# A change to a kernel

A Trainium2 kernel in raw Bass. Each change is traced through the code before it is run; then its result is given, and at the end why.

## The inputs

From the reference program:

~~~python
D_MODEL = 1024
BATCH = 1
SEQ = 1024
DEPTH = 1
DEC_BATCH = 8
DEC_SEQ = 1
PAST_LEN = 512
PAGE_SIZE = 128
D_MIX = D_MODEL
D_GROUP = D_MIX // 4
HEAD_DIM = D_GROUP // 4
H_FOX = D_GROUP // HEAD_DIM
H_NSA = D_GROUP // HEAD_DIM
G_NSA = 2
H_MEM = D_GROUP // HEAD_DIM
D_FOX = H_FOX * HEAD_DIM
D_NSA = H_NSA * HEAD_DIM
D_POOL = D_GROUP
D_MEMX = H_MEM * HEAD_DIM
KV_NSA = G_NSA * HEAD_DIM
POOL_WINDOWS = (2, 4, 8, 16)
N_POOL_GROUPS = len(POOL_WINDOWS)
POOL_GW = D_POOL // N_POOL_GROUPS
POOL_BUF = max(POOL_WINDOWS) - 1
N_MEM = 256
NSA_BLOCK = 64
NSA_TOPN = 16
NSA_WINDOW = 512
NSA_CMP_HID = 256
Q_BLOCK = 128
FGT_BIAS_MEAN = 3.0
RMS_EPS = 1e-6
NEG_INF = -1e30
FORCE_SCORE = 1e4
D_IN = 3 * D_FOX + H_FOX + D_NSA + 6 * KV_NSA + 3 * H_NSA + D_POOL + D_MEMX + D_MIX
kernel_name = "hymba_fox_nsa_pool_decoder_step"
F32 = jnp.float32
_drawn_inputs = setup_inputs
def setup_inputs(seed: int = 0) -> dict:
    key = jax.random.key(seed)
    k = jax.random.split(key, 24)
    n_pages = PAST_LEN // PAGE_SIZE
    n_used = DEC_BATCH * n_pages
    n_phys = n_used + max(1, n_used // 4)
    w_buf = min(NSA_WINDOW, PAST_LEN)
    def nrm(kk, shape, s=1.0):
        return s * jax.random.normal(kk, shape, F32)
    return {
        "x_prompt": nrm(k[0], (BATCH, SEQ, D_MODEL)),
        "x_sample": nrm(k[1], (DEC_BATCH, DEC_SEQ, D_MODEL)),
        "cache_fox_kv": nrm(k[2], (DEPTH, n_phys, PAGE_SIZE, 2, H_FOX, HEAD_DIM)),
        "cache_fox_lf": jax.nn.log_sigmoid(FGT_BIAS_MEAN + nrm(k[3], (DEPTH, n_phys, PAGE_SIZE, H_FOX))),
        "cache_nsa_kv": nrm(k[4], (DEPTH, n_phys, PAGE_SIZE, 4, G_NSA, HEAD_DIM)),
        "state_nsa_win": nrm(k[5], (DEPTH, DEC_BATCH, w_buf, 2, G_NSA, HEAD_DIM)),
        "state_pool": nrm(k[6], (DEPTH, DEC_BATCH, POOL_BUF, D_POOL)),
        "cache_mem_kv": nrm(k[7], (DEPTH, DEC_BATCH, N_MEM, 2, H_MEM, HEAD_DIM)),
        "page_table": jax.random.permutation(k[8], n_phys)[:n_used].reshape(DEC_BATCH, n_pages).astype(jnp.int32),
        "mem_prompt": nrm(k[9], (BATCH, N_MEM, D_MODEL)),
        "norm_g": 1.0 + nrm(k[10], (DEPTH, D_MODEL), 0.05),
        "w_in": nrm(k[11], (DEPTH, D_MODEL, D_IN), D_MODEL ** -0.5),
        "b_fgt": FGT_BIAS_MEAN + nrm(k[12], (DEPTH, H_FOX), 0.5),
        "nsa_pe": nrm(k[13], (DEPTH, 2, NSA_BLOCK, HEAD_DIM), 0.1),
        "nsa_w1": nrm(k[14], (DEPTH, 2, NSA_BLOCK * HEAD_DIM, NSA_CMP_HID), (NSA_BLOCK * HEAD_DIM) ** -0.5),
        "nsa_w2": nrm(k[15], (DEPTH, 2, NSA_CMP_HID, HEAD_DIM), (NSA_CMP_HID / 2.0) ** -0.5),
        "pool_w": nrm(k[16], (DEPTH, N_POOL_GROUPS, POOL_GW, POOL_GW), POOL_GW ** -0.5),
        "pool_scale": 1.0 + nrm(k[17], (DEPTH, D_POOL), 0.1),
        "w_mem_kv": nrm(k[18], (DEPTH, D_MODEL, 2 * D_MEMX), D_MODEL ** -0.5),
        "w_out": nrm(k[19], (DEPTH, D_MIX, D_MODEL), D_MIX ** -0.5),
        "final_g": 1.0 + nrm(k[20], (D_MODEL,), 0.05),
    }
def setup_inputs(seed=0):
    import zlib
    import numpy as np
    out = dict(_drawn_inputs(seed))
    spreads = {}
    factors = {'cache_fox_lf': 4.847, 'nsa_pe': 4.883}
    for name, (base, spread) in spreads.items():
        noise = np.random.default_rng([zlib.crc32(name.encode()), seed]).standard_normal(out[name].shape)
        drawn = base * np.exp(spread * noise) if base else spread * noise
        out[name] = jnp.asarray(drawn.astype(out[name].dtype))
    for name, factor in factors.items():
        out[name] = (out[name] * factor).astype(out[name].dtype)
    return out
~~~

## The kernel

This version passes the check below. Parts that the changes do not touch are left out, as marked.

~~~python
from contextlib import ExitStack
import concourse.bass as bass
from concourse import mybir
F32 = mybir.dt.float32
F32R = mybir.dt.float32r
BF16 = mybir.dt.bfloat16
I32 = mybir.dt.int32
ALU = mybir.AluOpType
ACT = mybir.ActivationFunctionType
AX = mybir.AxisListType
P = 128
D = 1024
KC = D // P
T = 1024
NB = 8
TT = T + NB
NQ = T // P
H = 4
DH = 64
SCALE = DH ** -0.5
NEG = -1e30
EPS = 1e-6
PAST = 512
NPG = PAST // P
NMEM = 256
WIN_T = 512 // P
CH = TT // 3
BLK = 64
NCB = T // BLK
SCB = PAST // BLK
SLOPES = [2.0 ** (-8.0 * (h + 1) / H) for h in range(H)]
POOLW = (2, 4, 8, 16)
R_PROMPT = 2 * NCB
R_ALL = R_PROMPT + 2 * NB * SCB
NJ = BLK // 2
C_FOXQ, C_FOXK, C_FOXV, C_F = 0, 256, 512, 768
C_NSAQ, C_NSAKV, C_G, C_POOL, C_MEMQ, C_Z = 772, 1028, 1796, 1808, 2064, 2320
TILES = [("memk", 0, 0), ("memk", 1, 128), ("memv", 0, 256), ("memv", 1, 384),
# ... lines 39 to 47 left out
AT = {(w, j): m for m, (w, j, _) in enumerate(TILES)}
DVE_TAKES = [sum(1 for w, _, _ in TILES[:m] if w not in ("z", "gate")) for m in range(NT + 1)]
VSI = {("foxv", 0): 0, ("foxv", 1): 1, ("kc", 0): 2, ("vc", 0): 3, ("vs", 0): 4, ("vw", 0): 5,
       ("pool", 0): 6, ("pool", 1): 7}
KNI = {"foxk": 0, "ks": 4, "kw": 6}
QNI = {"foxq": 0, "nsaq": 4, "memq": 8}
O_SLOT = [0, 2, 3, 1]
def attention_units():
    order = [7, 0, 6, 1, 5, 2, 4, 3]
    mem = [("mem", hp, i, 0, 2 * NMEM // P) for i in range(NQ) for hp in range(H // 2)]
    fox = [("fox", h, i, 0, i + 1) for i in order for h in range(H)]
    sel = [("sel", h, i, 0, i + 1) for i2 in range(0, NQ, 2) for h in range(H) for i in order[i2:i2 + 2]]
    win = [("win", h, i, max(0, i - WIN_T), min(i, WIN_T) + 1) for i2 in range(0, NQ, 2)
           for h in range(H) for i in order[i2:i2 + 2]]
    both = [u for a, b in zip(sel, win) for u in (a, b)]
    return mem, fox, both
MEM_U, FOX_U, NSA_U = attention_units()
UNITS = MEM_U + FOX_U + NSA_U
# ... lines 66 to 84 left out
         ("pool_map", 0), ("project", 24), ("sample_new", 0), ("project", 25), ("pool_map", 1), ("sample_keys", 0),
         ("sample_values", 0), ("mix", 0)]
PHASE = [(0, len(MEM_U)), (len(MEM_U), len(MEM_U) + len(FOX_U)), (len(MEM_U) + len(FOX_U), len(UNITS))]
ZK = AT["z", 3]
KEY_JOBS = [[range(10 * i + a, 10 * i + b) for a, b in ((0, 4), (4, 7), (7, 10))] for i in range(4)]
def ahead(u):
    return 4 if UNITS[u][0] == "mem" else 2
def score_bank(u):
    return u % 4 if ahead(u) == 4 else 2 * (u % 2)
def prob_slot(u):
    return u % 4 * 512 if ahead(u) == 4 else u % 2 * 1024
def even(g):
    return (g + 1) // 2
def odd(g):
    return g // 2
def build(nc, x_p, x_s, c_fox, c_lf, c_nsa, st_win, st_pool, c_mem, ptab, mem_p, norm_g, w_in, b_f, pe_, w1,
# ... lines 101 to 103 left out
    with ExitStack() as ctx:
        def sb(name, shape, dt=F32):
            return ctx.enter_context(nc.sbuf_tensor(name, shape, dt))
        def sem(name):
            return ctx.enter_context(nc.semaphore(name))
# ... lines 109 to 114 left out
        AUG = sb("AUG", [P, 8, TT])
        XT = sb("XT", [P, TT])
        NAT = sb("NAT", [P, NQ * 512])
        VW = sb("VW", [P, NQ * P])
        KW = sb("KW", [P, 4 * P])
        PP = sb("PP", [P, 4 * 1024])
        OB = sb("OB", [P, 4096 + NJ * (R_ALL + 1)])
        ident = sb("ident", [P, P])
# ... lines 123 to 130 left out
        stat = sb("stat", [P, 64])
# ... lines 132 to 164 left out
        woh = HH[:, 0:KC * D].rearrange("p (k t) -> p k t", k=KC)
        wol = HL[:, 0:KC * D].rearrange("p (k t) -> p k t", k=KC)
        mth, mtl = hh[:, :, T - NMEM:T], hl[:, :, T - NMEM:T]
        TH = WH[:, :, :, :].rearrange("p s k c -> p (s k c)")
        TL = WL[:, :, :, :].rearrange("p s k c -> p (s k c)")
        nat = NAT[:, :].rearrange("p (t c) -> p t c", t=NQ)
# ... lines 171 to 176 stand in the diff
        gbc = OB[:, 6144:7168]
        def pair_slot(q):
            if q < 16:
                where = PP[:, q * 256:(q + 1) * 256]
            elif 20 <= q < 28:
                where = NAT[:, (q - 20) * 512 + 256:(q - 19) * 512]
            else:
                where = VW[:, q % 4 * 256:(q % 4 + 1) * 256]
            return where.rearrange("p (a c) -> p a c", a=2)
        w1s = PP[:, :].rearrange("p (s j e) -> p s j e", s=2, j=8)
        HS = KW[:, 0:2 * R_ALL].rearrange("p (a r) -> p a r", a=2)
# ... lines 188 to 193 stand in the diff
            return PS[:, b0:b0 + 2, :].rearrange("p a c -> p (a c)")[:, 0:blocks * P]
        G2 = NAT[:, 0:2048].rearrange("p (s c) -> p s c", s=2)
# ... lines 196 to 234 left out
        s_eva = sem("s_eva")
# ... lines 236 to 240 left out
        s_S = sem("s_S")
        s_nm = sem("s_nm")
        s_P = sem("s_P")
        s_pT = sem("s_pT")
# ... lines 245 to 250 stand in the diff
        s_pb = sem("s_pb")
        s_v = sem("s_v")
# ... lines 253 to 256 left out
        s_aug = sem("s_aug")
# ... lines 258 to 280 left out
        s_g = sem("s_g")
# ... lines 282 to 322 left out
        X = OB[:, OT0:OT0 + PAST + 1]
# ... lines 324 to 337 left out
        def _(pe):
            mm, tr = nc.tensor.matmul, nc.tensor.transpose
# ... lines 340 to 371 left out
            def project(m):
# ... lines 373 to 375 left out
                if m >= 2:
                    pe.wait_ge(s_eva, m - 1)
# ... lines 378 to 398 left out
            def taken(m):
                pe.wait_ge(s_eva, m + 1)
                pe.wait_ge(s_evd, DVE_TAKES[m + 1])
            def natural(m):
                what = TILES[m][0]
                taken(m)
                halves = {"memk": ((0,), (1,)), "memv": ((0,), (1,)), "kw": ((4, 5), (6, 7))}.get(
                    what, (range(4), range(4, 8)))
# ... lines 407 to 414 stand in the diff
                        else:
                            last = tr(out[:, n * P:(n + 1) * P], XT[:, t * P:(t + 1) * P], ident[:, :])
                    last.then_inc(s_TA if side == 0 else s_TD, 1)
            def scores(u):
                what, h, i, k0, nk = UNITS[u]
                if u >= ahead(u):
                    pe.wait_ge(s_P, u - ahead(u) + 1)
# ... lines 422 to 429 stand in the diff
                slot = {"fox": 4 + h, "sel": 4 + h // 2, "win": 6 + h // 2}[what]
                masks = {nk - 1: m_diag}
# ... lines 432 to 442 left out
            def transpose_p(u):
                nk = UNITS[u][4]
                pe.wait_ge(s_P, u + 1)
# ... lines 446 to 453 left out
            def weigh_v(u):
                what, h, i, k0, nk = UNITS[u]
                if even(G0[u + 1]):
                    pe.wait_ge(s_cD, even(G0[u + 1]))
                if odd(G0[u + 1]):
# ... lines 459 to 472 stand in the diff
                         "win": vw[:, t, (h // 2) * DH:(h // 2 + 1) * DH]}[what]
                    last = mm(bk(6 + u % 2)[:, 0:DH],
                              PP[:, 2048 + prob_slot(u) + b * P:2048 + prob_slot(u) + (b + 1) * P], v,
                              start=(b == 0), stop=(b == nk - 1))
                last.then_inc(s_pv, 1)
            def attend(u0, u1):
                pe.wait_ge(s_fA, nA[0])
                pe.wait_ge(s_fD, nD[0])
                n = ahead(u0)
                for u in range(u0, u0 + n):
                    scores(u)
                for u in range(u0, u1):
                    transpose_p(u)
                    if u > u0:
                        weigh_v(u - 1)
                    if u + n < u1:
                        scores(u + n)
                weigh_v(u1 - 1)
                pe.wait_ge(s_on, u1)
                if even(G0[u1]):
                    pe.wait_ge(s_cD, even(G0[u1]))
                if odd(G0[u1]):
                    pe.wait_ge(s_cA, odd(G0[u1]))
# ... lines 496 to 505 left out
            def compress(kind):
                out = job_d()
                tr(out[:, 0:NJ], pes[:, kind, :], ident[64:96, 64:96]).then_inc(s_TD, 1)
# ... lines 509 to 552 left out
            def forget_t():
                pe.wait_ge(s_lf, 1)
                for half in range(2):
                    out = job_d()
                    for t in range(4):
# ... lines 558 to 564 stand in the diff
                for i in range(NQ):
                    for h in range(H):
                        last = mm(out[:, (4 * i + h) * NCB:(4 * i + h + 1) * NCB],
                                  AUG[0:DH + 2, h, i * P:(i + 1) * P], KCa[:, h // 2, :], start=True, stop=True)
# ... lines 569 to 585 left out
            def pool_last(j):
                taken(21 + j)
                out = job_d()
                tr(out[0:15, 0:P], PP[:, j * 1056 + T:j * 1056 + T + 15], ident[:, :]).then_inc(s_TD, 1)
# ... lines 590 to 666 left out
            def sample_values():
# ... lines 668 to 676 left out
                tr(out[0:NB * SCB, P:P + 32], XC[0:32, 16:16 + NB * SCB], ident[0:32, 0:32]).then_inc(s_TD, 1)
# ... lines 678 to 706 left out
            def values_new():
# ... lines 708 to 710 left out
                mm(PS[32:64, 6, 0:P], PTc[:, :], VCs[:, :], start=False, stop=True)
                mm(PS[64:96, 6, 0:P], PTn[:, 64:96], VNEW[:, 5 * P:6 * P], start=True, stop=True).then_inc(s_vn, 1)
            def values_turn():
                pe.wait_ge(s_vt, 1)
                mm(bk(7)[0:DH, 0:96], OACC[:, :], SELM[:, :], start=True, stop=True).then_inc(s_vo, 1)
# ... lines 716 to 722 stand in the diff
            def mix():
                jobs_taken()
# ... lines 725 to 727 left out
                pe.wait_ge(s_wol, KC)
# ... lines 729 to 747 left out
            for step, n in STEPS:
                if step == "item":
                    if n == 0:
                        pe.wait_ge(s_pc, 1)
# ... lines 752 to 762 left out
                elif step == "attend":
                    if n == 0:
                        taken(6)
# ... lines 766 to 772 stand in the diff
                        attend(len(MEM_U) + len(FOX_U), len(UNITS))
                elif step == "gates":
# ... lines 775 to 802 left out
        def _(act):
            act1 = nc.scalar.activation
            nA, own = [0], [0]
            def link(ins):
                own[0] += 1
                ins.then_inc(s_a, 1)
                act.wait_ge(s_a, own[0])
# ... lines 810 to 815 left out
            def copy(out, in_, scale=None):
                if scale is None:
                    return act1(out, in_, ACT.Copy)
                return act1(out, in_, ACT.Copy, scale=scale)
            def square(i):
# ... lines 821 to 823 left out
                if j == 0:
                    act.wait_ge(s_pc, 1)
# ... lines 826 to 830 left out
            def hi(i):
# ... lines 832 to 834 left out
                dst = mth[:, :, i * P:(i + 1) * P] if i < 2 else hh[:, :, (i - 2) * P:(i - 2) * P + rows]
                copy(dst, src).then_inc(s_hi, 1)
            def take(m):
# ... lines 838 to 841 left out
                news = PS[0:DH, 3 * s + 2, CH - NB:CH]
                cut = lambda ap: ap.rearrange("p (c t) -> p c t", c=3)
                if what == "gate":
                    act.wait_ge(s_TD, mark["natural", 3][1])
                    copy(cut(XT[0:16, :]), PS[0:16, 3 * s:3 * s + 3, 0:CH]).then_inc(s_eva, 1)
# ... lines 847 to 853 stand in the diff
                        act.wait_ge(s_TD, 3)
# ... lines 855 to 861 stand in the diff
                    copy(cut(AUG[0:DH, slot, :]), src).then_inc(s_eva, 1)
                else:
                    copy(VS[0:DH, VSI[what, j], :], news)
                    if what == "pool":
                        copy(cut(PP[0:DH, j * 1056 + 15:j * 1056 + 15 + TT]), src).then_inc(s_eva, 1)
                    else:
                        xt_free(act, m)
                        copy(cut(XT[0:DH, :]), src).then_inc(s_eva, 1)
            def take_chunk(m, c):
# ... lines 871 to 874 left out
                act1(AUG[:, TILES[m][1], c * CH:(c + 1) * CH], bk(1 + c)[:, 0:CH],
                     ACT.Silu).then_inc(s_eva if c == 2 else s_zt, 1)
            def natural(m):
                what, j, _ = TILES[m]
                out = job()
                nat_free(act, m)
# ... lines 881 to 886 stand in the diff
                    if u < u1:
                        act.wait_ge(s_nm, u + 1)
                        if u >= n:
                            act.wait_ge(s_pT, G0[u - n + 1])
                        c, nk, k = prob_slot(u), UNITS[u][4], u % 8
                        if UNITS[u][0] == "mem":
# ... lines 893 to 899 stand in the diff
                            act1(PP[:, c:c + nk * P], flat(score_bank(u), nk), ACT.Exp, bias=stat[:, k:k + 1],
                                 accum_out=stat[:, 16 + k:17 + k]).then_inc(s_P, 1)
                    v = u - n + 1
                    if v >= u0:
                        for g in range(G0[v], G0[v + 1]):
                            if g % 2:
                                act.wait_ge(s_pT, g + 1)
                                if v >= n:
                                    act.wait_ge(s_pv, v - n + 1)
                                c = 4 * (g - G0[v])
# ... lines 910 to 915 stand in the diff
            const(bfb[:, :], b_f.partition_broadcast(P))
            const(pes[:, :, :], pe_[0].rearrange("k (j r) d -> j k (r d)", r=2))
# ... lines 918 to 922 left out
            for step, n in STEPS:
# ... lines 924 to 938 left out
                elif step == "gates":
                    act.wait_ge(s_fgv, 1)
                    act1(fga[:, :, 0:H], fga[:, :, 0:H], ACT.Exp, scale=-1.0)
                    act1(fga[:, :, H:16], FG[:, :, H:16], ACT.Exp, scale=-1.0).then_inc(s_fga, 1)
                    act.wait_ge(s_fga, 1)
                    act1(fga[:, :, 0:H], fga[:, :, 0:H], ACT.Ln, bias=1.0).then_inc(s_fga, 1)
                elif step == "compress":
                    act.wait_ge(s_eva, AT["vc" if n else "kc", 0] + 1)
# ... lines 947 to 962 left out
                elif step == "cmp_scores":
                    act.wait_ge(s_cmv, 1)
                    act1(PP[:, 0:512], PP[:, 0:512], ACT.Exp).then_inc(s_cma, 1)
# ... lines 966 to 997 left out
                elif step == "sample_values":
# ... lines 999 to 1009 left out
                    for j in range(KC):
                        act.wait_ge(s_wo[j % 4], 16 * (j // 4 + 1))
                        copy(woh[:, :, j * P:(j + 1) * P], wo_raw(j)).then_inc(s_woh, 1)
                elif step == "mix":
                    def hi_part(t):
                        cols = NB if t == NQ else P
                        act.wait_ge(s_g, t + 1)
                        if t >= 2:
                            act.wait_ge(s_y, t - 1)
                        gg = G2[:, t % 2, :].rearrange("p (k c) -> p k c", k=KC)[:, :, 0:cols]
                        hv = TH[:, (t % 2) * 1024:(t % 2 + 1) * 1024].rearrange("p (k c) -> p k c", k=KC)[:, :, 0:cols]
                        copy(hv, gg).then_inc(s_gh, 1)
# ... lines 1022 to 1035 left out
        def _(dve):
            v = nc.vector
            nD, own = [0], [0]
            def link(ins):
                own[0] += 1
                ins.then_inc(s_v, 1)
                dve.wait_ge(s_v, own[0])
# ... lines 1043 to 1048 left out
            def normalise(i):
# ... lines 1050 to 1058 left out
                v.scalar_tensor_tensor(out=xn[0:rows, j % 2, :], in0=xr[0:rows, i % 4, :],
                                       scalar=rms[0:rows, 16 + j:17 + j], in1=gbc[0:rows, :],
                                       op0=ALU.mult, op1=ALU.mult).then_inc(s_xn, 1)
# ... lines 1062 to 1071 left out
            def take(m):
# ... lines 1073 to 1076 left out
                dve.wait_ge(s_proj, m + 1)
                src = PS[DH:P, 3 * s:3 * s + 3, 0:CH]
# ... lines 1079 to 1085 stand in the diff
                        dve.wait_ge(s_TD, 3)
# ... lines 1087 to 1093 stand in the diff
                    last = v.tensor_copy(cut(AUG[0:DH, slot, :]), src)
                else:
# ... lines 1096 to 1105 left out
            def natural(m):
# ... lines 1107 to 1109 left out
                n = {"memk": 1, "memv": 1, "kw": 2}.get(what, 4)
                dst, c = nat_place(what, j)
                done(v.tensor_copy(dst[:, n:2 * n, c:c + P], out[:, 0:n * P].rearrange("p (t c) -> p t c", c=P)))
            def negmax(u):
                nk = UNITS[u][4]
# ... lines 1115 to 1136 stand in the diff
                link(v.reciprocal(r, stat[:, 16 + u % 8:17 + u % 8]))
                if what == "fox":
                    v.tensor_scalar(dst, src, r, None, ALU.mult).then_inc(s_on, 1)
                else:
                    g = H + 3 * h + (1 if what == "sel" else 2)
# ... lines 1142 to 1152 stand in the diff
                            if u >= n:
                                dve.wait_ge(s_pv, u - n + 1)
                            c = 4 * (g - G0[u])
                            blocks = min(4, UNITS[u][4] - c)
                            o = 2048 + prob_slot(u) + c * P
                            v.tensor_copy(PP[:, o:o + blocks * P], bk(4)[:, 0:blocks * P]).then_inc(s_cD, 1)
# ... lines 1159 to 1163 left out
            def pool_mean(j):
                dve.wait_ge(s_eva, 22 + j)
# ... lines 1166 to 1187 left out
            for step, n in STEPS:
# ... lines 1189 to 1205 left out
                elif step == "gates":
                    dve.wait_ge(s_pc, 2)
# ... lines 1208 to 1223 left out
                    v.scalar_tensor_tensor(out=fga[:, :, 0:H], in0=lf[:, :, :], scalar=-1.0, in1=lf[:, :, :],
                                           op0=ALU.mult, op1=ALU.max).then_inc(s_fgv, 1)
# ... lines 1226 to 1229 left out
                    v.reciprocal(fga[:, :, H:16], fga[:, :, H:16]).then_inc(s_gate, 1)
                    dve.wait_ge(s_gate, 1)
                elif step == "forget":
                    for half in range(2):
                        out = job()
                        ini = 0.0 if half == 0 else OB[0:H, 511:512]
                        v.tensor_tensor_scan(OB[0:H, half * 512:(half + 1) * 512], onesc[0:H, 0:1].to_broadcast([H, 512]),
                                             out[0:H, :], ini, ALU.mult, ALU.add).then_inc(s_fD, 1)
                        dve.wait_ge(s_fD, nD[0])
                    v.tensor_scalar(OB[0:H, 1024:2048], OB[0:H, 0:1024], -1.0, None, ALU.mult).then_inc(s_c, 1)
# ... lines 1240 to 1347 left out
                elif step == "sample_values":
# ... lines 1349 to 1367 left out
                    v.tensor_reduce(XC[0:32, 4:5], XC[0:32, 8:16], AX.X, ALU.max, negate=True).then_inc(s_sx, 1)
# ... lines 1369 to 1376 left out
                    v.tensor_tensor(XC[0:32, 16:80].rearrange("p (b n) -> p b n", b=NB),
                                    E8[0:32, :].unsqueeze(2).to_broadcast([32, NB, SCB]),
                                    XC[0:32, 8:16].unsqueeze(1).to_broadcast([32, NB, SCB]), ALU.mult).then_inc(s_px, 1)
# ... lines 1380 to 1393 left out
                elif step == "mix":
                    def sample_pair(p):
                        dve.wait_ge(s_vr, 8 * (p + 1))
                        tmp = VTMP.rearrange("p (q d) -> p q d", d=DH)
                        v.tensor_tensor(tmp, bk(6 + p % 2).rearrange("p (q d) -> p q d", d=DH),
                                        MASK[:, 2 * p:2 * p + 2, :].rearrange("p b h -> p (b h)").unsqueeze(2)
                                        .to_broadcast([P, 8, DH]), ALU.mult).then_inc(s_ve, 1)
# ... lines 1401 to 1422 left out
                    def gate(t):
                        cols = NB if t == NQ else P
                        gg = G2[:, t % 2, :].rearrange("p (k c) -> p k c", k=KC)[:, :, 0:cols]
                        sz = AUG[:, :, t * P:t * P + cols]
                        if t >= 2:
                            dve.wait_ge(s_gh, t - 1)
                        if t == NQ:
                            sample_outputs()
                            v.tensor_tensor(gg, oTs[:, :, :], sz, ALU.mult).then_inc(s_g, 1)
# ... lines 1432 to 1438 stand in the diff
                        part = lambda x_: x_[:, (t % 2) * 1024:(t % 2 + 1) * 1024].rearrange(
                            "p (k c) -> p k c", k=KC)[:, :, 0:cols]
                        v.tensor_tensor(part(TL), gg, part(TH).bitcast(F32), ALU.subtract).then_inc(s_gl, 1)
                    def final(t):
# ... lines 1443 to 1448 left out
                        v.scalar_tensor_tensor(out=y1, in0=y1, scalar=rms[0:rows, 16 + t:17 + t], in1=gf[0:rows, :],
                                               op0=ALU.mult, op1=ALU.mult).then_inc(s_yo, 1)
# ... lines 1451 to 1473 left out
        def _(pool):
            g = nc.gpsimd
            own = [0]
            def link(ins):
                own[0] += 1
                ins.then_inc(s_pb, 1)
                pool.wait_ge(s_pb, own[0])
            link(g.memset(ident[:, :], 0.0))
            link(g.affine_select(out=ident[:, :], in_=ident[:, :], compare_op=ALU.not_equal, fill=1.0, base=0,
                                 pattern=[[-1, P]], channel_multiplier=1))
            g.memset(epsc[:, :], EPS)
            g.memset(onesc[:, :], 1.0).then_inc(s_pc, 1)
            ones = onesc[:, 0:1].unsqueeze(2).to_broadcast([P, KC, P])
            def split(s, landed, hi_, lo_, count):
                pool.wait_ge(s_w[s], landed)
                g.tensor_tensor(hi_, WR[:, s, :, :], ones, ALU.mult).then_inc(s_wcp, 1)
# ... lines 1490 to 1497 left out
            pool.wait_ge(s_pc, 1)
# ... lines 1499 to 1506 left out
            g.iota(BC[:, :], pattern=[[BLK, SCB]], base=BLK - 1 - PAST, channel_multiplier=0,
                   allow_small_or_imprecise_dtypes=True)
            g.iota(rcnt[:, :, :], pattern=[[0, 2], [1, 16]], base=1, channel_multiplier=0,
                   allow_small_or_imprecise_dtypes=True)
# ... lines 1511 to 1513 left out
            link(g.affine_select(out=m_diag[:, :], in_=m_diag[:, :], compare_op=ALU.is_ge, fill=NEG, base=0,
                                 pattern=[[-1, P]], channel_multiplier=1))
            link(g.memset(m_win[:, :], 0.0))
            link(g.affine_select(out=m_win[:, :], in_=m_win[:, :], compare_op=ALU.is_ge, fill=NEG, base=0,
                                 pattern=[[1, P]], channel_multiplier=-1))
            link(g.memset(m_cmp[:, :, :], 0.0))
            link(g.affine_select(out=m_cmp[:, :, :], in_=m_cmp[:, :, :], compare_op=ALU.is_ge, fill=NEG,
                                 base=-(BLK - 1), pattern=[[P, NQ], [-BLK, NCB]], channel_multiplier=1))
            link(g.memset(seen0[:, :], 1.0))
            link(g.affine_select(out=seen0[:, :], in_=seen0[:, :], compare_op=ALU.is_ge, fill=0.0,
                                 base=-(BLK - 1), pattern=[[-BLK, NCB]], channel_multiplier=1))
            for br in range(4):
                r = slice(32 * br, 32 * br + 32)
                link(g.memset(E8[r, :], 1.0))
                link(g.affine_select(out=E8[r, :], in_=E8[r, :], compare_op=ALU.is_ge, fill=0.0, base=0,
# ... lines 1529 to 1544 stand in the diff
            pool.wait_ge(s_pc, 3)
            with pool.Fori(4, NT // 2) as it:
# ... lines 1547 to 1550 left out
        def _(sp):
# ... lines 1552 to 1561 left out
            def load_w(m):
                if m >= 2:
                    sp.wait_ge(s_split, m - 1)
                if m == AT["gate", 0]:
                    for dst, c, sem_ in ((slice(0, H), C_F, s_w[m % 2]), (slice(H, 16), C_G, s_wg)):
                        sp.dma_start(WR[:, m % 2, :, dst],
                                     win[:, c:c + dst.stop - dst.start].rearrange("(k p) c -> p k c", p=P)).then_inc(sem_, 16)
# ... lines 1569 to 1574 left out
            def load_pair(q):
                kind, n, half = q // 16, (q % 16) // 2, q % 2
                if q == 0:
                    sp.wait_ge(s_on, PHASE[0][1])
# ... lines 1579 to 1583 left out
                for a in range(2):
                    pg = page(NPG * n + 2 * half + a)
                    for g in range(2):
                        src = c_nsa[0, bass.ds(pg, 1), :, kind, g, :].rearrange("o (j r) d -> (o j) r d", r=2)
                        dst = pair_slot(q)[a * DH:(a + 1) * DH, g, :].rearrange("p (r d) -> p r d", r=2)
                        sp.dma_start(dst, src).then_inc(s_pair[n], 16)
# ... lines 1590 to 1595 left out
            def store_nat(dst, what):
                sp.dma_start(dst, what).then_inc(s_nst, 16)
# ... lines 1598 to 1613 left out
            sp.wait_ge(s_pt, 16)
            jobs_done("natural", 3)
# ... lines 1616 to 1621 stand in the diff
            sp.dma_start(o_lf[0, 0].rearrange("(t p) h -> p t h", p=P), lf[:, 0:NQ, :]).then_inc(s_st, 16)
# ... lines 1623 to 1629 stand in the diff
                load_w(10 + n)
                if n < 4:
# ... lines 1632 to 1634 left out
            store_nat(o_foxkv[0, 0].rearrange("(t p) a h d -> p t (a h d)", p=P), nat)
            load_w(15)
            load_w(16)
            for q in range(16, 20):
# ... lines 1639 to 1645 stand in the diff
                load_pair(q)
            load_w(17)
# ... lines 1648 to 1671 left out
            sp.wait_ge(s_on, len(UNITS))
# ... lines 1673 to 1687 left out
            def load_kv(b, br, kv, pn, slots):
                if br in (0, 1):
                    for pg in range(NPG):
                        if br == 0:
                            dst = slots[0][:, pg * 256:(pg + 1) * 256]
                            src = c_fox[0, bass.ds(pn[pg], 1), :, kv, :, :].rearrange("o t h d -> (o t) (h d)")
                        else:
                            dst = slots[1][:, pg * P:(pg + 1) * P]
                            src = c_nsa[0, bass.ds(pn[pg], 1), :, 2 + kv, :, :].rearrange("o t g d -> (o t) (g d)")
                        sp.dma_start(dst, src).then_inc(s_kv[br], 16)
# ... lines 1698 to 1714 left out
            for dst, c in ((GC[32:64, 0:1], 1), (GC[64:96, 0:1], 2), (GC[0:32, 1:2], 0)):
                sp.dma_start(dst, fga[0:NB, NQ, H + c:16:3]).then_inc(s_sd, 16)
# ... lines 1717 to 1820 left out
~~~

## The check

Each version is built for the chip and then run in the instruction-level simulator with its race detector on. The run must end, and the outputs must be finite and agree with the reference within bounds. A version can fail by a data race, a semaphore race, a deadlock, NaN or inf, wrong values, a read of memory that it has not written, or a refusal by the build. The simulator fills memory that was never written with NaN and refuses most reads of bytes that still belong to an earlier tile. The race detector takes semaphore waits and drains, with what follows from them, as order. Queue order serves between TensorE's matmuls and transposes, except in the row-tile case below; on another engine it does not order a compute instruction's write after an earlier compute instruction's read, whatever the distance. It also counts as data races, when nothing orders them, two engines on one PSUM bank and 32-partition quadrant, reads included; two matmuls from different row tiles of one tiling mode into one bank and quadrant; and two Pool instructions in which different Q7 cores both read or both write the same 16 partitions, the cores being counted from each operand's start partition. A wait on an engine's compute instruction covers its earlier compute instructions. Most reads of SBUF or PSUM bytes last written under another tensor's name are refused, padding included.

## Change 1, to the kernel above

~~~diff
--- before.py
+++ after.py
@@ -171,6 +171,9 @@
         vw = VW[:, :].rearrange("p (t c) -> p t c", t=NQ)
         kw = KW[:, :].rearrange("p (t c) -> p t c", t=4)
         o_nat = OB[:, 0:8192].rearrange("p (g t c) -> p g t c", g=4, t=NQ)
+        oTm = OB[:, 2048:4096].rearrange("p (j t) -> p j t", j=2)
+        RB = KW[:, 0:256].rearrange("p (s c) -> p s c", s=2)
+        RT = KW[:, 256:512].rearrange("p (s c) -> p s c", s=2)
         FT = OB[:, 4096:4096 + NJ * (R_ALL + 1)].rearrange("p (j r) -> p j r", j=NJ)
         xr = OB[:, 0:4096].rearrange("p (s c) -> p s c", s=4)
         xn = OB[:, 4096:6144].rearrange("p (s c) -> p s c", s=2)
@@ -188,6 +191,8 @@
         PS = ctx.enter_context(nc.psum_tensor("PS", [P, 8, 512], F32))
         def bk(i):
             return PS[:, i, :]
+        def mem_scores(u):
+            return PS[:, 2 * (u % 2):2 * (u % 2) + 2, u % 4 // 2 * NMEM:(u % 4 // 2 + 1) * NMEM]
         def flat(b0, blocks):
             if blocks <= 4:
                 return bk(b0)[:, 0:blocks * P]
@@ -245,6 +250,8 @@
         s_cD = sem("s_cD")
         s_cA = sem("s_cA")
         s_pv = sem("s_pv")
+        s_rb = sem("s_rb")
+        s_rt = sem("s_rt")
         s_on = sem("s_on")
         s_cst = sem("s_cst")
         s_pc = sem("s_pc")
@@ -407,8 +414,10 @@
                 for side, tiles in enumerate(halves):
                     out = job_a() if side == 0 else job_d()
                     for n, t in enumerate(tiles):
-                        if what in ("memk", "foxk", "ks", "kw"):
-                            slot = 4 + {"memk": 2 * TILES[m][1], "foxk": 2 * TILES[m][1], "ks": 0, "kw": 2}[what]
+                        if what == "memk":
+                            last = tr(out[:, n * P:(n + 1) * P], AUG[:, 6 + TILES[m][1], t * P:(t + 1) * P], ident[:, :])
+                        elif what in ("foxk", "ks", "kw"):
+                            slot = 4 + {"foxk": 2 * TILES[m][1], "ks": 0, "kw": 2}[what]
                             for a in range(2):
                                 last = tr(out[:, n * P + a * DH:n * P + a * DH + DH],
                                           AUG[0:DH, slot + a, t * P:(t + 1) * P], ident[0:DH, 0:DH])
@@ -422,8 +431,9 @@
                 s0 = score_bank(u)
                 if what == "mem":
                     for e in range(2):
-                        last = mm(bk(s0)[:, e * NMEM:(e + 1) * NMEM], AUG[0:DH, 2 * h + e, i * P:(i + 1) * P],
-                                  AUG[0:DH, 4 + 2 * h + e, 0:NMEM], start=True, stop=True)
+                        r = slice(e * DH, (e + 1) * DH)
+                        last = mm(mem_scores(u)[:, e, :], AUG[r, 2 + h, i * P:(i + 1) * P],
+                                  AUG[r, 6 + h, 0:NMEM], start=True, stop=True)
                     last.then_inc(s_S, 1)
                     return
                 rows = DH + 2
@@ -459,14 +469,17 @@
                     pe.wait_ge(s_cA, odd(G0[u + 1]))
                 if u >= 2:
                     pe.wait_ge(s_on, u - 1)
+                if what == "mem":
+                    for t in range(2):
+                        for e in range(2):
+                            o = 2048 + prob_slot(u) + (2 * e + t) * P
+                            mm(bk(6 + u % 2)[e * DH:(e + 1) * DH, 0:P],
+                               nat[:, t, 256 + (2 * h + e) * DH:256 + (2 * h + e + 1) * DH], PP[:, o:o + P],
+                               start=(t == 0), stop=(t == 1))
+                    pe.wait_ge(s_rb, u + 1)
+                    tr(bk(6 + u % 2)[:, P:2 * P], RB[:, u % 2, :], ident[:, :]).then_inc(s_pv, 1)
+                    return
                 for b in range(nk):
-                    if what == "mem":
-                        e, t = b // 2, b % 2
-                        last = mm(bk(6 + u % 2)[:, e * DH:(e + 1) * DH],
-                                  PP[:, 2048 + prob_slot(u) + b * P:2048 + prob_slot(u) + (b + 1) * P],
-                                  nat[:, t, 256 + (2 * h + e) * DH:256 + (2 * h + e + 1) * DH],
-                                  start=(t == 0), stop=(t == 1))
-                        continue
                     t = k0 + b
                     v = {"fox": nat[:, t, 256 + h * DH:256 + (h + 1) * DH],
                          "sel": nat[:, t, 384 + (h // 2) * DH:384 + (h // 2 + 1) * DH],
@@ -558,7 +571,7 @@
                         last = tr(out[0:H, t * P:(t + 1) * P], lf[:, 4 * half + t, :], ident[:, :])
                     last.then_inc(s_TD, 1)
             def cmp_scores():
-                pe.wait_ge(s_aug, 48)
+                pe.wait_ge(s_aug, 128)
                 jobs_taken()
                 taken(16)
                 out = job_d()
@@ -716,7 +729,7 @@
             def turn(t):
                 if t:
                     pe.wait_ge(s_g, t)
-                for c in range(KC):
+                for c in range(6):
                     last = tr(bk(4 + c // 4)[:, (c % 4) * P:(c % 4 + 1) * P],
                               o_nat[:, O_SLOT[c // 2], t, (c % 2) * P:(c % 2 + 1) * P], ident[:, :])
                 last.then_inc(s_oT, 1)
@@ -766,7 +779,7 @@
                         attend(0, len(MEM_U))
                     elif n == 1:
                         taken(12)
-                        pe.wait_ge(s_aug, 32)
+                        pe.wait_ge(s_aug, 64)
                         attend(len(MEM_U), len(MEM_U) + len(FOX_U))
                     else:
                         taken(20)
@@ -847,7 +860,7 @@
                 elif what == "z":
                     act1(cut(AUG[:, j, :]), PS[:, 3 * s:3 * s + 3, 0:CH], ACT.Silu).then_inc(s_eva, 1)
                 elif what == "memk":
-                    copy(AUG[0:DH, 4 + 2 * j, 0:NMEM], bk(4 + s)[0:DH, 0:NMEM]).then_inc(s_eva, 1)
+                    copy(AUG[0:DH, 6 + j, 0:NMEM], bk(4 + s)[0:DH, 0:NMEM]).then_inc(s_eva, 1)
                 elif what == "memv":
                     if j:
                         act.wait_ge(s_TA, 3)
@@ -855,7 +868,7 @@
                     copy(XT[0:DH, 0:NMEM], bk(4 + s)[0:DH, 0:NMEM]).then_inc(s_eva, 1)
                 elif what in QNI:
                     copy(QNs[:, QNI[what] + 2 * j, :], news, SCALE)
-                    copy(cut(AUG[0:DH, 2 * j, :]), src, SCALE).then_inc(s_eva, 1)
+                    copy(cut(AUG[0:DH, 2 + j if what == "memq" else 2 * j, :]), src, SCALE).then_inc(s_eva, 1)
                 elif what in KNI:
                     slot = {"foxk": 4 + 2 * j, "ks": 4, "kw": 6}[what]
                     copy(KNs[:, KNI[what] + 2 * j, :], news)
@@ -881,6 +894,9 @@
                 n = {"memk": 1, "memv": 1, "kw": 2}.get(what, 4)
                 dst, c = nat_place(what, j)
                 copy(dst[:, 0:n, c:c + P], out[:, 0:n * P].rearrange("p (t c) -> p t c", c=P)).then_inc(s_fA, 1)
+            def turned(u):
+                act.wait_ge(s_pv, u + 1)
+                copy(RT[:, u % 2, :], bk(6 + u % 2)[:, P:2 * P]).then_inc(s_rt, 1)
             def attend(u0, u1):
                 n = ahead(u0)
                 for u in range(u0, u1 + n - 1):
@@ -893,7 +909,7 @@
                             for e in range(2):
                                 k = 2 * (u % 8) + e
                                 last = act1(PP[:, c + e * NMEM:c + (e + 1) * NMEM],
-                                            bk(score_bank(u))[:, e * NMEM:(e + 1) * NMEM], ACT.Exp,
+                                            mem_scores(u)[:, e, :], ACT.Exp,
                                             bias=stat[:, k:k + 1], accum_out=stat[:, 16 + k:17 + k])
                             last.then_inc(s_P, 1)
                         else:
@@ -910,6 +926,10 @@
                                 blocks = min(4, UNITS[v][4] - c)
                                 o = 2048 + prob_slot(v) + c * P
                                 copy(PP[:, o:o + blocks * P], bk(5)[:, 0:blocks * P]).then_inc(s_cA, 1)
+                        if UNITS[v][0] == "mem" and v > u0:
+                            turned(v - 1)
+                if UNITS[u0][0] == "mem":
+                    turned(u1 - 1)
             def const(dst, src):
                 act.dma_start(dst, src).then_inc(s_cst, 16)
             act.dma_start(gbc, norm_g.partition_broadcast(P)).then_inc(s_gb, 16)
@@ -1079,7 +1099,7 @@
                 news = PS[DH:P, 3 * s + 2, CH - NB:CH]
                 cut = lambda ap: ap.rearrange("p (c t) -> p c t", c=3)
                 if what == "memk":
-                    last = v.tensor_copy(AUG[0:DH, 5 + 2 * j, 0:NMEM], bk(4 + s)[DH:P, 0:NMEM])
+                    last = v.tensor_copy(AUG[DH:P, 6 + j, 0:NMEM], bk(4 + s)[DH:P, 0:NMEM])
                 elif what == "memv":
                     if j:
                         dve.wait_ge(s_TA, 3)
@@ -1087,7 +1107,8 @@
                     last = v.tensor_copy(XT[DH:P, 0:NMEM], bk(4 + s)[DH:P, 0:NMEM])
                 elif what in QNI:
                     v.tensor_scalar(QNs[:, QNI[what] + 2 * j + 1, :], news, SCALE, None, ALU.mult)
-                    last = v.tensor_scalar(cut(AUG[0:DH, 2 * j + 1, :]), src, SCALE, None, ALU.mult)
+                    dst = AUG[DH:P, 2 + j, :] if what == "memq" else AUG[0:DH, 2 * j + 1, :]
+                    last = v.tensor_scalar(cut(dst), src, SCALE, None, ALU.mult)
                 elif what in KNI:
                     slot = {"foxk": 5 + 2 * j, "ks": 5, "kw": 7}[what]
                     v.tensor_copy(KNs[:, KNI[what] + 2 * j + 1, :], news)
@@ -1115,22 +1136,18 @@
                 dve.wait_ge(s_S, u + 1)
                 if UNITS[u][0] == "mem":
                     k = 2 * (u % 8)
-                    v.tensor_reduce(stat[:, k:k + 2], bk(score_bank(u)).rearrange("p (e c) -> p e c", e=2), AX.X,
-                                    ALU.max, negate=True).then_inc(s_nm, 1)
+                    v.tensor_reduce(stat[:, k:k + 2], mem_scores(u), AX.X, ALU.max, negate=True).then_inc(s_nm, 1)
                     return
                 v.tensor_reduce(stat[:, u % 8:u % 8 + 1], flat(score_bank(u), nk), AX.X, ALU.max,
                                 negate=True).then_inc(s_nm, 1)
             def norm(u):
                 what, h, i, _, _ = UNITS[u]
+                if what == "mem":
+                    dve.wait_ge(s_rt, u + 1)
+                    v.tensor_tensor(oTm[:, h, i * P:(i + 1) * P], bk(6 + u % 2)[:, 0:P], RT[:, u % 2, :],
+                                    ALU.mult).then_inc(s_on, 1)
+                    return
                 dve.wait_ge(s_pv, u + 1)
-                if what == "mem":
-                    k = 2 * (u % 8)
-                    r = stat[:, 32 + k:34 + k]
-                    link(v.reciprocal(r, stat[:, 16 + k:18 + k]))
-                    v.tensor_tensor(o_nat[:, 1, i, h * P:(h + 1) * P].rearrange("p (e d) -> p e d", e=2),
-                                    bk(6 + u % 2)[:, 0:P].rearrange("p (e d) -> p e d", e=2),
-                                    r.unsqueeze(2).to_broadcast([P, 2, DH]), ALU.mult).then_inc(s_on, 1)
-                    return
                 dst = o_nat[:, {"fox": 0, "sel": 2, "win": 2}[what], i, h * DH:(h + 1) * DH]
                 src = bk(6 + u % 2)[:, 0:DH]
                 r, c = stat[:, 32 + u % 8:33 + u % 8], stat[:, 48 + u % 8:49 + u % 8]
@@ -1142,11 +1159,22 @@
                     link(v.tensor_tensor(c, r, fga[:, i, g:g + 1], ALU.mult))
                     v.scalar_tensor_tensor(out=dst, in0=src, scalar=c, in1=dst, op0=ALU.mult,
                                            op1=ALU.add).then_inc(s_on, 1)
+            def spread_sums(u):
+                k = 2 * (u % 8)
+                r = stat[:, 32 + k:34 + k]
+                dve.wait_ge(s_P, u + 1)
+                if u >= 2:
+                    dve.wait_ge(s_pv, u - 1)
+                link(v.reciprocal(r, stat[:, 16 + k:18 + k]))
+                v.tensor_copy(RB[:, u % 2, :].rearrange("p (e d) -> p e d", e=2),
+                              r.unsqueeze(2).to_broadcast([P, 2, DH])).then_inc(s_rb, 1)
             def attend(u0, u1):
                 n = ahead(u0)
                 for u in range(u0, u0 + n):
                     negmax(u)
                 for u in range(u0, u1):
+                    if UNITS[u][0] == "mem":
+                        spread_sums(u)
                     for g in range(G0[u], G0[u + 1]):
                         if g % 2 == 0:
                             dve.wait_ge(s_pT, g + 1)
@@ -1432,7 +1460,9 @@
                         else:
                             dve.wait_ge(s_oT, t + 1)
                             src = PS[:, 4:6, :].rearrange("p a (k c) -> p (a k) c", k=4)
-                            v.tensor_tensor(gg, src, sz, ALU.mult).then_inc(s_g, 1)
+                            v.tensor_tensor(gg[:, 0:6, :], src[:, 0:6, :], sz[:, 0:6, :], ALU.mult)
+                            v.tensor_tensor(gg[:, 6:8, :], oTm[:, :, t * P:(t + 1) * P], sz[:, 6:8, :],
+                                            ALU.mult).then_inc(s_g, 1)
                         dve.wait_ge(s_gh, t + 1)
                         if t >= 2:
                             dve.wait_ge(s_y, t - 1)
@@ -1529,16 +1559,15 @@
                                      pattern=[[-H, NB]], channel_multiplier=1))
                 link(g.affine_select(out=E8[r, :], in_=E8[r, :], compare_op=ALU.is_ge, fill=0.0, base=H - 1,
                                      pattern=[[H, NB]], channel_multiplier=-1))
-            g.memset(AUG[DH:DH + 2, :, :], 1.0).then_inc(s_pc, 1)
+            link(g.memset(AUG[DH:DH + 2, 0:2, :], 1.0))
+            g.memset(AUG[DH:DH + 2, 4:6, :], 1.0).then_inc(s_pc, 1)
             pool.wait_ge(s_pc, 2)
-            link(g.iota(AUG[96:98, 0:4, :], pattern=[[0, 4], [1, TT]], base=0, channel_multiplier=0,
-                        allow_small_or_imprecise_dtypes=True))
-            for h in range(H):
-                link(g.tensor_scalar(AUG[96:98, h, :], AUG[96:98, h, :], -SLOPES[h], None, ALU.mult))
-                link(g.memset(AUG[96:97, h, :], SLOPES[h]))
-            link(g.memset(AUG[96:98, 4:8, :], 1.0))
-            link(g.iota(AUG[96:97, 4:8, :], pattern=[[0, 4], [1, TT]], base=0, channel_multiplier=0,
-                        allow_small_or_imprecise_dtypes=True))
+            for c in (0, 4):
+                link(g.iota(AUG[96:100, c:c + 2, :], pattern=[[0, 2], [1, TT]], base=0, channel_multiplier=0,
+                            allow_small_or_imprecise_dtypes=True))
+            for h, c in enumerate((0, 1, 4, 5)):
+                link(g.tensor_scalar(AUG[96:98, c, :], AUG[96:98, c, :], -SLOPES[h], None, ALU.mult))
+                link(g.memset(AUG[96:97, c, :], SLOPES[h]))
             link(g.memset(KCa[DH:DH + 2, :, :], 1.0))
             g.iota(KCa[DH:DH + 1, :, :], pattern=[[0, 2], [BLK, NCB]], base=BLK - 1, channel_multiplier=0,
                    allow_small_or_imprecise_dtypes=True).then_inc(s_pc, 1)
@@ -1616,6 +1645,10 @@
             store_nat(o_memkv[0, 0].rearrange("(t p) a h d -> p t (a h d)", p=P), nat[:, 0:2, :])
             load_w(7)
             load_w(8)
+            sp.wait_ge(s_on, PHASE[0][1])
+            sp.wait_ge(s_pc, 2)
+            sp.dma_start(AUG[64:66, 2:4, :], AUG[64:66, 0:2, :]).then_inc(s_aug, 16)
+            sp.dma_start(AUG[64:66, 6:8, :], AUG[64:66, 4:6, :]).then_inc(s_aug, 16)
             for q in range(4):
                 load_pair(q)
             sp.wait_ge(s_lf, 1)
@@ -1623,7 +1656,7 @@
             sp.dma_start(o_lf_s[0, :, 0, :], lf[0:NB, NQ, :]).then_inc(s_st, 16)
             load_w(9)
             sp.wait_ge(s_c, 1)
-            sp.wait_ge(s_pc, 2)
+            sp.wait_ge(s_aug, 32)
             sp.dma_start(AUG[65:66, 0:4, 0:T], OB[0:H, 0:1024]).then_inc(s_aug, 16)
             sp.dma_start(AUG[64:65, 4:8, 0:T], OB[0:H, 1024:2048]).then_inc(s_aug, 16)
             for n in range(5):
@@ -1639,7 +1672,10 @@
                 load_pair(q)
             sp.wait_ge(s_on, PHASE[1][1])
             sp.wait_ge(s_pc, 3)
-            sp.dma_start(AUG[64:66, :, :], AUG[96:98, :, :]).then_inc(s_aug, 16)
+            for c in (0, 4):
+                sp.dma_start(AUG[64:66, c // 2:c // 2 + 2, :], AUG[96:98, c:c + 2, :]).then_inc(s_aug, 16)
+            for c in (0, 4):
+                sp.dma_start(AUG[64:65, 4 + c // 2:6 + c // 2, :], AUG[98:99, c:c + 2, :]).then_inc(s_aug, 16)
             load_w1(0)
             load_w1(1)
             for q in range(20, 23):
~~~

### Trace

1. The hunks in order.
   - Views: `oTm` = OB 2048:4096, `RB` = KW 0:256, `RT` = KW 256:512.
   - `mem_scores(u)`: banks `2*(u%2)` and the next one, column half `u%4//2`.
   - Semaphores `s_rb`, `s_rt`.
   - PE `natural`: memk is transposed from slots 6, 7 over 128 partitions.
   - PE `scores`: mem uses rows 0:64 and 64:128, into `mem_scores`.
   - PE `weigh_v`: transposed mem output in bank 6+u%2, then a transpose of `RB` beside it.
   - `cmp_scores` waits for 128; `turn` does 6 transposes; the fox wait is 64.
   - ACT: memk/memq destinations, `turned`, exp from `mem_scores`.
   - DVE: destinations, `negmax`, `norm`, `spread_sums`, `gate` split in two.
   - Pool: AUG constant rows at partitions 64:66 and 96:100.
   - SP: two copy DMAs after the mem phase, four for the slopes, new thresholds on `s_aug`.

2. Bank map of `mem_scores`, by hand.
   - u=0: banks 0,1, columns 0:256.
   - u=1: banks 2,3, columns 0:256.
   - u=2: banks 0,1, columns 256:512.
   - u=3: banks 2,3, columns 256:512.
   - u=4: the same place as u=0.
   
   The old version gave unit u the bank u%4 alone. Now units 0 and 2 share two banks, as do 1 and 3.

3. Can the two row tiles meet in one bank? e=0 reads rows 0:64 and always writes an even bank (0 or 2). e=1 reads rows 64:128 and always writes an odd bank (1 or 3). The e index selects the bank for every u, so different row tiles never share a bank here. Each output is one 256-column matmul with start and stop, so clearing another half's bits loses no sum. Data bytes of units 0 and 2 are disjoint.

4. Can PE write a bank while another engine reads it? PE `attend(0, 16)` begins with `for u in range(u0, u0 + n): scores(u)` with n = 4. `scores` waits only `if u >= ahead(u): pe.wait_ge(s_P, u - ahead(u) + 1)`, so units 0 to 3 are issued without any wait among them. The body is fully visible down to `last.then_inc(s_S, 1)`.
   - `scores(0)` raises `s_S` to 1.
   - DVE `negmax(0)` passes `dve.wait_ge(s_S, u + 1)` = 1 and reduces `mem_scores(0)`: banks 0 and 1, all four quadrants.
   - PE goes on with `scores(1)` and then `scores(2)`, which writes banks 0 and 1, columns 256:512, all partitions.
   
   Neither side waits on the other: PE has no wait on `s_nm` or `s_P` before `scores(2)`, and DVE asks for 1, not 3. Disjoint columns do not help, since the Trainium skill's page PSUM — Partial Sum Buffer says that any two different engines in one bank and quadrant collide, even at disjoint columns.

5. Steady state. `scores(4)` waits `s_P` >= 1, so exp(0) is over, but it writes banks 0,1 where unit 2 lives. `negmax(2)` and exp(2) may be reading those banks; exp(2) is covered only by `s_P` >= 3. In general `scores(u+4)` is unordered with the readers of unit u+2. The last mem unit issued this way, 15, waits `s_P` >= 12, while unit 13 (banks 2,3) is still to be read. The conflict recurs all through the phase.

6. Readers against each other. ACT exp(0) waits `s_nm` >= 1 and reads banks 0,1. DVE does `negmax(0..3)` back to back; `negmax(2)` waits only for `s_S` >= 3 and reads banks 0,1 as well. Nothing orders exp(0) with `negmax(2)`. Reads count too, so this is a second pair.

7. Does bank 6+u%2 hold? PE writes it in `weigh_v(u)` after `s_on` >= u-1, then transposes `RB` and raises `s_pv`. ACT `turned(u)` waits `s_pv` u+1, copies and raises `s_rt`. DVE `norm(u)` waits `s_rt` u+1 before reading. The three accesses form a chain. The two output halves use partitions 0:64 and 64:128 with full K=128, so they are column tiles, and each accumulates in its own quadrants. The multiply takes one PSUM input and one SBUF input, which is legal.

8. `RB` and `RT` reuse. `spread_sums(u)` waits `s_pv` >= u-1, so the transpose of unit u-2 has read its slot. `turned(u)` follows `s_pv` u+1, which PE reaches only after `s_on` >= u-1, so `norm(u-2)` has read `RT`. `spread_sums` links the reciprocal before its copy. Both are sound.

9. Cycle check. For unit v-1, PE does `transpose_p(v)` and then `weigh_v(v-1)`, which needs `s_rb` >= v from `spread_sums(v-1)`, whose input is exp(v-1). ACT calls `turned(v-1)` after its copies for v, whose inputs come from `transpose_p(v)`, issued before. The DVE placement of `norm` is left out; no cycle shows in the printed lines.

10. `s_aug` counts. Two copies give 32, two forget rows 64, four slope DMAs 128. The waits 32, 64 and 128 each take the full total issued so far, since SP issues the forget rows only after 32 and the slopes only after `s_on` PHASE[1][1]. The sums match the constants.

11. Constant rows. Query rows 96 and 97 of slots 0,1,4,5 get slope and -slope·pos; row 98 keeps the iota and supplies key row 64 of slots 4:8. Key row 65 stays 1.0 from the memset and the copy to 6:8. Slots 2,3,6,7 on partitions 64:128 belong to memq/memk until `s_on` PHASE[0][1], for which the copies wait. Values agree.

12. `oTm` takes the bytes of old `o_nat` slot 1, and `turn` covers slots 0, 2, 3 in banks 4 and 5, columns for c<6. `gate` reads just `src[:, 0:6]`. The two writes into `gg` are disjoint, and a wait on the second covers the first.

13. Weighing. The only fault found is the sharing of score banks between units two apart with a lookahead of four. The first pair is PE `scores(2)` against DVE `negmax(0)` on banks 0 and 1, with no semaphore in either direction, so an order-based detector should see it on any schedule. The bytes are disjoint and values would be right; the expected failure is a PSUM bank conflict, reported as a data race.

Verdict before the run: it fails with a data race (chance of passing: 5 in 100).

### Result

The version failed with a data race.

~~~text
PsumBankConflict: PSUM bank conflict (core 0): DVE READ(PS) and the earlier PE WRITE(PS) both use PSUM bank 0, partitions 0-31, and nothing orders them: the earlier instruction is PE instruction #413 and engine DVE is only synchronized with PE instructions through #410.
Prior Instruction I-522 :  PE Matmult out=[dt.float32@PS_set+256:[[4096, 128], [1, 256]]] in=[dt.float32@AUG_set+6192:[[8256, 64], [1, 256]], dt.float32@AUG_set+2192:[[8256, 64], [1, 128]]] start_tensor_calc=True stop_tensor_calc=True tile_size=(64, 128) tile_position=(0, 0) 
Current Instruction I-7083 : DVE TensorReduce wait:S[s_S]>=1 out=[dt.float32@stat_set:[[64, 128], [1, 2]]] in=[dt.float32@PS_set:[[4096, 128], [512, 2], [1, 256]]] op=AluOpType.max axis=AxisListType.X negate=True  update:S[s_nm]++1
~~~

## Trying a fix

Step 4 found it: PE #413 (I-522) is the matmul of `scores(2)`, writing PS at +256 in bank 0, while DVE I-7083 is `negmax(0)`, waiting only for `s_S` >= 1. Four units of two banks need eight; scores have four, so `ahead` must be 2.

~~~diff
--- before.py
+++ after.py
@@ -89,5 +89,5 @@
 KEY_JOBS = [[range(10 * i + a, 10 * i + b) for a, b in ((0, 4), (4, 7), (7, 10))] for i in range(4)]
 def ahead(u):
-    return 4 if UNITS[u][0] == "mem" else 2
+    return 2
 def score_bank(u):
     return u % 4 if ahead(u) == 4 else 2 * (u % 2)
~~~

`scores(u)` now waits for `s_P` >= u-1, so exp(u-2), and through `s_nm` `negmax(u-2)`, has left its two banks; neighbouring units use the other pair. `prob_slot` moves to 1024-wide slots inside the same PP ranges. The risk is a cycle through `turned` and `norm` in left-out DVE lines, but the order of `negmax` and `norm` relative to the lookahead is unchanged. A hidden fault in the constant rows remains possible. Chance of passing: 80 in 100.

The patched version passed the check.

The run confirms that a lookahead of two orders each write to a score bank behind its readers, and no second fault showed; the patched version was not run on a chip. The patch cures the fault. It gives up two of the four memory units in flight, and the column half in `mem_scores` no longer adds a place to work ahead. The forecast's line on the order of `norm` and `negmax` was a guess at left-out lines.

## Why change 1 failed

The deciding rule is in the Trainium skill's page PSUM — Partial Sum Buffer and in the message: two engines may not use one bank and quadrant at once, whatever the columns. Before the change each unit had bank `u % 4` alone, reused only after `s_P`. The page measures error status and wrong reads at disjoint columns, so on a chip the run could end with an error and wrong values when the accesses overlap (not run).

The trace in hindsight. The verdict before the run was right. Step 4 decided it and named the very pair; step 2 supplied the bank map. Step 5 is right for `scores(4)` and its numbers recount: unit 15 waits for `s_P` >= 12 while unit 13 is in banks 2 and 3, and exp(13) is unordered with it. Its general sentence is too wide, because it counts only the `s_P` wait. From u=1 on, `scores(u+4)` also follows `weigh_v(u-1)`, whose `s_rb` wait covers `spread_sums(u-1)` and the earlier `negmax(u+2)`. For even u from 2 on, its `s_cA` wait covers ACT's copy for unit u-1, which ACT issues after exp(u+2). Two points here rest on left-out lines: that each memory unit is one transpose group in `G0`, and, beyond u=1, the place of `negmax` in the DVE loop. The exp stays unordered for odd u, so the conflict does recur. The second pair, exp(0) against `negmax(2)` in step 6, is not in the patched version: `negmax(2)` needs `s_S` >= 3, and `scores(2)` now follows exp(0). The message shows only the first pair. Step 9 left the place of `norm` open because its line is not printed; the passing run met no deadlock. The patch does not touch the `s_aug` counts and constant rows of steps 10 and 11.

To carry over. When a change lays PSUM score tiles across more banks, count the banks times the units in flight: if units that no wait orders share a bank and quadrant, disjoint columns do not protect a unit's reader from another unit's matmul, or from another engine's read.
